# A change to a kernel

A Trainium2 kernel in Tile. Each change is traced through the code before it is run; then its result is given, and at the end why.

## The inputs

From the reference program:

~~~python
D_MODEL = 1024
BATCH = 1
SEQ = 1024
DEPTH = 1
SSM_D_INNER = D_MODEL
SSM_HEAD_DIM = 64
SSM_HEADS = SSM_D_INNER // SSM_HEAD_DIM
SSM_GROUPS = 4
SSM_D_STATE = 128
SSM_CONV = 4
SSM_CHUNK = 128
SSM_CONV_DIM = SSM_D_INNER + 2 * SSM_GROUPS * SSM_D_STATE
SB_HEAD_DIM = 128
SB_HEADS = 4
SB_QBLK = 128
NSA_HEAD_DIM = 64
NSA_Q_HEADS = 8
NSA_KV_HEADS = 2
CMP_STRIDE = 16
CMP_LEN = 2 * CMP_STRIDE
SEL_BLOCK = 64
N_SEL = 8
WINDOW = 512
NSA_QBLK = 32
D_FF = 11 * D_MODEL // 4
FFN_CONV = 3
NORM_EPS = 1e-6
NEG = -1e30
BIG = 1e30
IN_SPLIT_SIZES = (SSM_D_INNER, SSM_CONV_DIM, SSM_HEADS, 3 * SB_HEADS * SB_HEAD_DIM,
                  NSA_Q_HEADS * NSA_HEAD_DIM, 6 * NSA_KV_HEADS * NSA_HEAD_DIM, 3 * NSA_Q_HEADS, 3 * D_MODEL)
D_IN = sum(IN_SPLIT_SIZES)
kernel_name = "hybrid_ssd_stickbreak_nsa_block"
~~~

The reference program's inputs, by name, type and shape:

~~~text
x: float32 [1, 1024, 1024]
pre_mix_norm: float32 [1, 1024]
w_in: float32 [1, 1024, 9000]
ssm_conv_w: float32 [1, 4, 2048]
ssm_conv_b: float32 [1, 2048]
ssm_dt_bias: float32 [1, 16]
ssm_a_log: float32 [1, 16]
ssm_d: float32 [1, 16]
ssm_norm: float32 [1, 1024]
cmp_pos_k: float32 [1, 32, 64]
cmp_w1_k: float32 [1, 2048, 64]
cmp_w2_k: float32 [1, 64, 64]
cmp_pos_v: float32 [1, 32, 64]
cmp_w1_v: float32 [1, 2048, 64]
cmp_w2_v: float32 [1, 64, 64]
w_br_ssm: float32 [1, 1024, 1024]
w_br_sb: float32 [1, 512, 1024]
w_br_nsa: float32 [1, 512, 1024]
w_out: float32 [1, 1024, 1024]
post_mix_norm: float32 [1, 1024]
pre_ffn_norm: float32 [1, 1024]
ffn_w_up: float32 [1, 1024, 5632]
ffn_conv_w: float32 [1, 3, 5632]
ffn_conv_b: float32 [1, 5632]
ffn_w_down: float32 [1, 2816, 1024]
post_ffn_norm: float32 [1, 1024]
~~~

## The kernel

This version passes the check below. Parts that the changes do not touch are left out, as marked.

~~~python
import itertools
from contextlib import ExitStack
import numpy as np
import concourse.bass as bass
import concourse.tile as tile
from concourse import mybir
from concourse._compat import with_exitstack
F32 = mybir.dt.float32
R32 = mybir.dt.float32r
BF = mybir.dt.bfloat16
AF = mybir.ActivationFunctionType
OP = mybir.AluOpType
AX = mybir.AxisListType.X
PSUM = bass.MemoryType.PSUM
DRAM = bass.MemoryType.DRAM
T = 1024
DM = 1024
EPS = 1e-6
NEG = -1e30
# ... lines 20 to 22 left out
PV_PRE, PV_FFN, PV_SSM, PV_D, PV_CW, PV_CB, PV_FW, PV_FB, PV_PM, PV_PF = np.cumsum(
    [0, 8, 8, 8, 8, 64, 16, 132, 44, 8]).tolist()
PV_N = PV_PF + 8
C_ID, C_TI, C_MD, C_ME, C_TS, C_NT, C_NO = [128 * i for i in range(7)]
# ... lines 27 to 42 left out
    aug = np.zeros((2, 64, T), f)
# ... lines 44 to 64 left out
    add = np.where(valid, np.where(forced, f(1e30), f(0)), f(NEG)).astype(f)
# ... lines 66 to 69 left out
def layout(a):
# ... lines 71 to 92 left out
    wfm = units(w, np.concatenate(cols))
# ... lines 94 to 110 left out
    up = g["ffn_w_up"]
    dn = g["ffn_w_down"]
    dns = [units(dn[c * 128:(c + n) * 128], ar(DM)) for c, n in DOWN]
    out.update(
        xT=np.ascontiguousarray(x.T), wfm=wfm, pv=np.ascontiguousarray(pv),
# ... lines 116 to 118 left out
        w1=np.ascontiguousarray(np.stack([g["cmp_w1_k"], g["cmp_w1_v"]]).reshape(2, 32, 64, 64)
                                .transpose(0, 2, 1, 3)),
        w2=np.ascontiguousarray(np.stack([g["cmp_w2_k"], g["cmp_w2_v"]])),
        wb_ssm=units(g["w_br_ssm"], ar(DM)), wb_sb=units(g["w_br_sb"], ar(DM)),
        wb_nsa=units(g["w_br_nsa"], ar(DM)), wo=units(g["w_out"], ar(DM)),
# ... lines 124 to 132 stand in the diff
def trunk(ctx: ExitStack, tc: tile.TileContext, A: dict, outT: bass.AP, dbg=None):
# ... lines 134 to 141 stand in the diff
    dram = ctx.enter_context(tc.tile_pool(name="scratch", reuse_waits="tile", bufs=1, space=DRAM))
    wp = ctx.enter_context(tc.tile_pool(name="w", reuse_waits="tile", bufs=1))
    TABLE = "natural_log_exp_and_others"
    nc.scalar.preload_act_table_set(TABLE)
    tab = cp.tile([128, C_N], F32, name="tab")
    pv = cp.tile([128, PV_N], F32, name="pv")
    ones = cp.tile([128, 128], F32, name="ones")
    V.memset(ones, 1.0)
    ident = tab[:, C_ID:C_ID + 128]
    tri_i = tab[:, C_TI:C_TI + 128]
    rtab = cp.tile([128, 384], R32, name="rtab")
    tri_s_r, neg_tri_r, neg_one_r = [rtab[:, 128 * i:128 * (i + 1)] for i in range(3)]
    def rsqrt_mean(r, v, ps, n):
        V.tensor_scalar(v, ps, 1.0 / n, EPS, op0=OP.mult, op1=OP.add)
        act(r, v, AF.Ln)
        act(r, r, AF.Exp, scale=-0.5)
        V.tensor_tensor(v, v, r, op=OP.mult)
        V.tensor_tensor(v, v, r, op=OP.mult)
        V.tensor_scalar(v, v, -0.5, 1.5, op0=OP.mult, op1=OP.add)
        V.tensor_tensor(r, r, v, op=OP.mult)
    def sigmoid(dst, src):
        act(dst, src, AF.Exp, scale=-1.0)
        act(dst, dst, AF.Ln, bias=1.0)
        act(dst, dst, AF.Exp, scale=-1.0)
    def pvc(base, i, n=1):
        return pv[:, base + i:base + i + n]
    scr = {}
    def scratch(name, shape):
        scr[name] = dram.tile(shape, F32, name=name, tag=name)
        return scr[name]
    y_d = scratch("y_d", [16 * 128, T])
    g_d = scratch("g_d", [24 * 128, T])
# ... lines 174 to 187 stand in the diff
        out = []
        for h in halves:
            ps = pool.tile([128, 512], F32, name="dense", tag="dense")
            for k in range(nk):
                s = slice(k * 128, (k + 1) * 128)
                for a, b in ((hi, 0), (hi, 1), (lo, 0)):
# ... lines 194 to 199 stand in the diff
        n = len(taps) - 1
        act(o[:, hs(h)], ps, AF.Identity, bias=bias, scale=taps[0])
        if h == 0:
            V.tensor_copy(halo[:, :n], ps[:, 512 - n:])
        for d in range(1, n + 1):
            V.scalar_tensor_tensor(o[:, h * 512 + d:(h + 1) * 512], ps[:, :512 - d], taps[d],
                                   o[:, h * 512 + d:(h + 1) * 512], op0=OP.mult, op1=OP.add)
            if h == 1:
                V.scalar_tensor_tensor(o[:, 512:512 + d], halo[:, n - d:n], taps[d], o[:, 512:512 + d],
                                       op0=OP.mult, op1=OP.add)
# ... lines 210 to 213 left out
    psd = st1.enter_context(tc.tile_pool(name="psd", reuse_waits="tile", bufs=2, space=PSUM))
    psa = st1.enter_context(tc.tile_pool(name="psa", reuse_waits="tile", bufs=1, space=PSUM))
    def h_rhs(k, h):
        s = slice(h * 512, (h + 1) * 512)
        return h_hi[:, k, s], h_lo[:, k, s]
    PS_BUFS = dict(s=2, t=2, o=1, b=1)
    def ps_(tag, dt=F32):
        return psa.tile([128, 512], dt, name="ps_" + tag, tag=tag, bufs=PS_BUFS[tag])
    def ps_s():
        return ps_("s")
    def ps_t():
# ... lines 225 to 232 stand in the diff
    tmw = start.enter_context(tc.tile_pool(name="tm_w", side="right", reuse_waits="tile", bufs=1))
    n1 = ExitStack()
    n1p = n1.enter_context(tc.tile_pool(name="n1", side="right", reuse_waits="tile", bufs=1))
    def load_x(h):
        xs = []
        for k in range(8):
            x = n1p.tile([128, 512], F32, name=f"x{k}", bufs=2)
            nc.sync.dma_start(x, A["xT"][k * 128:(k + 1) * 128, hs(h)])
            xs.append(x)
        return xs
    def norm(h, xs):
        ps = psd.tile([128, 512], F32, name="dense", tag="dense")
        for k in range(8):
            sq = n1p.tile([128, 512], F32, name="sq", bufs=2)
# ... lines 247 to 255 left out
    def load_tm(ci):
        ws = []
        n = 2 * (TM_CHUNKS[ci][1] - TM_CHUNKS[ci][0])
        for p in range(4):
            raw = tmw.tile([128, 592], F32, name="traw", bufs=2)[:, :n]
            nc.sync.dma_start(raw, A[f"wtm{ci}"][p])
            hi = tmw.tile([128, 592], R32, name="thi", bufs=4)[:, :n]
            lo = tmw.tile([128, 592], R32, name="tlo", bufs=4)[:, :n]
# ... lines 264 to 272 left out
    nc.sync.dma_start(tab, A["c_tab"])
    norm(1, xs[1])
    n1.close()
    V.tensor_copy(rtab, tab[:, C_TS:C_TS + 384])
    U_CMP, U_SB, U_SSM, U_GATE = 0, 2, 14, 38
    def unit_steps(u, evict):
        w = load_w(A["wfm"][u], 1024)
        for h in range(2):
# ... lines 281 to 286 stand in the diff
        def take(self, n):
            for _ in itertools.islice(self.g, n):
                pass
        def rest(self):
# ... lines 291 to 307 stand in the diff
    nsa_stage(nc, tc, nsa, locals(), start)
    nsa.close()
    sb = ExitStack()
    sb_stage(nc, tc, sb, locals())
    sb.close()
# ... lines 313 to 322 left out
def nsa_stage(nc, tc, es, env, start):
    E = L(env)
    A, act, V, P, mm, tr, fl = E.A, E.act, E.V, E.P, E.mm, E.tr, E.fl
    ident, ps_s, ps_t, ps_o, ps_b, ps_tb = E.ident, E.ps_s, E.ps_t, E.ps_o, E.ps_b, E.ps_tb
    kp = es.enter_context(tc.tile_pool(name="nsa_k", reuse_waits="tile", bufs=1))
    qtm = kp.tile([128, 8, 512], F32, name="qtm")
    V1 = kp.tile([128, 8, 2, 2, 65], F32, name="V1")
    sg = kp.tile([128, 8, 24], F32, name="sg")
    KC = [kp.tile([128, 128], F32, name=f"KC{g}") for g in range(2)]
    VC = [kp.tile([128, 128], F32, name=f"VC{g}") for g in range(2)]
# ... lines 333 to 346 left out
    wk = early.enter_context(tc.tile_pool(name="nsa_w", side="right", reuse_waits="tile", bufs=1))
# ... lines 348 to 388 left out
        def evict(h, ps):
            for b in range(2):
                V.tensor_tensor(kk[b][:, :, h * 32:(h + 1) * 32], ps.rearrange("p (c l) -> p l c", l=16),
                                pos[:, s, b * 16:(b + 1) * 16, None].to_broadcast([128, 16, 32]), op=OP.add)
        for _ in E.unit_steps(E.U_CMP + s, evict):
# ... lines 394 to 401 left out
        pt = ps_b()
# ... lines 403 to 424 left out
    kg = es.enter_context(tc.tile_pool(name="nsa_kg", reuse_waits="tile", bufs=1))
    K1s = [[kg.tile([128, T], R32, name=f"K1_{g}_{a}") for a in range(2)] for g in range(2)]
    K2s = [[kg.tile([128, T], R32, name=f"K2_{g}_{a}") for a in range(2)] for g in range(2)]
# ... lines 428 to 432 left out
    def keys(g):
        K1, K2 = K1s[g], K2s[g]
# ... lines 435 to 453 left out
    nc.sync.dma_start(hv, bass.AP(tensor=A["hv"].tensor, offset=A["hv"].offset, ap=[[0, 128], [16, 2], [1, 16]]))
    dz = wk.tile([128, 8, 16], F32, name="dz")
    V.tensor_tensor(dz, dtr[:, :, 0:16], hv[:, 0:1, :].to_broadcast([128, 8, 16]), op=OP.add)
    da = wk.tile([128, 8, 16], F32, name="da")
    act(da, dz, AF.Abs)
    act(da, da, AF.Exp, scale=-1.0)
    act(da, da, AF.Ln, bias=1.0)
# ... lines 461 to 473 stand in the diff
    start.close()
    wk = es.enter_context(tc.tile_pool(name="nsa_q", reuse_waits="tile", bufs=2))
    def compressed(g, i):
        qs = qtm[:, i, g * 256:(g + 1) * 256]
        pq = ps_b()
        for a in range(2):
# ... lines 480 to 485 stand in the diff
        bias = wk.tile([128, 256], F32, name="cbias")
        nc.sync.dma_start(bias, A["c_bias"][g * 8 + i])
        p = wk.tile([128, 4, 64], F32, name="cp")
        pf = p.rearrange("p h n -> p (h n)")
        V.tensor_tensor(pf, ps, bias, op=OP.add)
        m4 = wk.tile([128, 8], F32, name="m4")
        V.tensor_reduce(m4[:, :4], p, axis=AX, op=OP.max)
        V.tensor_tensor(p, p, m4[:, :4, None].to_broadcast([128, 4, 64]), op=OP.subtract)
        act(pf, pf, AF.Exp)
        V.tensor_reduce(m4[:, 4:8], p, axis=AX, op=OP.add)
# ... lines 496 to 499 left out
        aug = wk.tile([128, 4, 32], BF, name="aug", bufs=3)
        P.memset(aug, 0.0)
        P.tensor_copy(aug[:, :, 0:3], qa[:, i, g * 4:(g + 1) * 4, :])
        if i >= 4:
            imp = wk.tile([128, 64], F32, name="imp")
            V.tensor_reduce(imp, p.rearrange("p h n -> p n h"), axis=AX, op=OP.add)
            im = wk.tile([128, 16], F32, name="im")
            iv = imp.rearrange("p (b r) -> p b r", r=4)
            V.tensor_reduce(im, iv, axis=AX, op=OP.add)
            V.tensor_tensor(im[:, 0:15], im[:, 0:15], iv[:, 1:16, 0], op=OP.add)
            V.tensor_tensor(im, im, fa[:, i, 0, :], op=OP.mult)
            V.tensor_tensor(im, im, fa[:, i, 1, :], op=OP.add)
            top = wk.tile([128, 8], F32, name="top")
            V.max(top, im)
            left = wk.tile([128, 16], F32, name="left")
# ... lines 515 to 536 stand in the diff
            tr(p1[:, h * 128:(h + 1) * 128], qd[:, h].rearrange("p a d -> p (a d)"), ident)
# ... lines 538 to 553 stand in the diff
                parts = [(lo, hi)] if hi - lo <= 512 else [(lo, lo + (hi - lo) // 256 * 128),
                                                          (lo + (hi - lo) // 256 * 128, hi)]
                for n, (c0, c1) in enumerate(parts):
                    pm = ps_t()
                    w = c1 - c0
                    edge = a == 1 and i >= 4 and c0 == lo
                    last = c1 == hi
                    mm(pm[:, :w], Q1[0:96, h * 128:(h + 1) * 128], K1[a][0:96, c0:c1], start=True,
                       stop=not (edge or last))
                    if edge:
                        mm(pm[:, 0:128], ident_b, mask_e, start=False, stop=not last)
# ... lines 565 to 570 stand in the diff
        MM = wk.tile([128, 4, 32], BF, name="MM")
        P.memset(MM, 0.0)
# ... lines 573 to 594 stand in the diff
                                channel_multiplier=-1)
            elif a == 1 and kb == i - 4:
# ... lines 597 to 660 stand in the diff
    A, act, V, P, mm, tr, fl = E.A, E.act, E.V, E.P, E.mm, E.tr, E.fl
    ident, ps_s, ps_t, ps_o, ps_b = E.ident, E.ps_s, E.ps_t, E.ps_o, E.ps_b
    hd = es.enter_context(tc.tile_pool(name="sb_h", reuse_waits="tile", bufs=2))
    wk = es.enter_context(tc.tile_pool(name="sb_w", reuse_waits="tile", bufs=2))
    def project(h, res):
        q_hi = hd.tile([128, T], R32, name="q_hi")
        q_lo = hd.tile([128, T], R32, name="q_lo")
        k_hi = hd.tile([128, T], R32, name="k_hi")
        k_lo = hd.tile([128, T], R32, name="k_lo")
        v = hd.tile([128, 8, 128], F32, name="v")
        res.extend((q_hi, q_lo, k_hi, k_lo, v))
# ... lines 672 to 679 left out
        def ev_v(c, ps):
            vT = hd.tile([128, 512], F32, name="vT")
            act(vT, ps, AF.Copy)
            pt = E.psd.tile([128, 512], F32, name="dense", tag="dense")
# ... lines 684 to 689 left out
    def chain(h, c, ps_z, ps_out, q_hi, q_lo, k_hi, k_lo, v):
        def tl(nm, dt=F32, bufs=None):
            return wk.tile([128, 512], dt, name=nm, tag=f"{nm}{c}", bufs=bufs)
        po = ps_out()
# ... lines 694 to 696 left out
        for kb in range(top, -1, -1):
            j = kb - 4 * c
            c0 = min(max(j, 0) * 128, 256)
            qs = slice(c * 512 + c0, (c + 1) * 512)
            ks = slice(kb * 128, (kb + 1) * 128)
            dg = slice(c0, (j + 1) * 128)
            def strict(x):
                if j >= 0:
                    P.affine_select(x[:, dg], x[:, dg], pattern=[[1, (j + 1) * 128 - c0]], compare_op=OP.is_ge,
                                    fill=0.0, base=c0 - 128 * j - 1, channel_multiplier=-1)
            pz = ps_z()
# ... lines 708 to 723 left out
            if kb > 0:
                if kb == top:
                    P.memset(R[:, :c0], 0.0)
                    P.tensor_copy(R[:, c0:], a[:, c0:])
                else:
                    P.tensor_tensor(R[:, c0:], R[:, c0:], a[:, c0:], op=OP.add)
                Rs = (tl("r_hi", R32), tl("r_lo", R32))
                act(Rs[0], R, AF.Copy)
                V.tensor_tensor(Rs[1], R, fl(Rs[0]), op=OP.subtract)
            yield
            act(a[:, c0:], pz[:, c0:], AF.Exp)
# ... lines 735 to 741 stand in the diff
        gens = [chain(h, 1, ps_s, ps_o, *qkv), chain(h, 0, ps_t, ps_b, *qkv)]
        n = m = 0
        while gens:
            for x in list(gens):
                if len(gens) == 2 and x is gens[1] and n % 2:
                    continue
                if next(x, 0) == 0:
                    gens.remove(x)
                m += 1
                if m % SB_FILL == 0:
                    fill.take(1)
            n += 1
    st = [[] for _ in range(4)]
    E.Fill(project(0, st[0])).rest()
    g0, g1 = N_GATES
    cut = [g0 + (g1 - g0) * n // 4 for n in range(5)]
    for h in range(4):
        more = [project(h + 1, st[h + 1])] if h < 3 else []
        fill = E.Fill(*more, E.gates(cut[h], cut[h + 1]))
        attend(h, fill, *st[h])
        fill.rest()
def ssd_stage(nc, tc, es, env):
    E = L(env)
    A, act, V, P, mm, tr, fl = E.A, E.act, E.V, E.P, E.mm, E.tr, E.fl
    ident, ps_s, ps_t, ps_o, ps_b, pvc = E.ident, E.ps_s, E.ps_t, E.ps_o, E.ps_b, E.pvc
    gi = es.enter_context(tc.tile_pool(name="ssd_g", reuse_waits="tile", bufs=2))
    wk = es.enter_context(tc.tile_pool(name="ssd_w", reuse_waits="tile", bufs=2))
    tri_i = E.tri_i
    def silu(dst, src, tmp):
        E.sigmoid(tmp, src)
        V.tensor_tensor(dst, src, tmp, op=OP.mult)
    def project(q, res):
        for u in range(6):
            o = gi.tile([128, T], F32, name=f"ssm{u}")
            res.append(o)
            if u < 4:
                cu = q * 4 + u
                halo = wk.tile([128, 4], F32, name="halo")
            def evict(h, ps):
                x = o[:, E.hs(h)]
                if u < 4:
                    E.conv(o, h, ps, [pvc(PV_CW, 4 * cu + 3 - d) for d in range(4)], pvc(PV_CB, cu), halo)
                tmp = wk.tile([128, 512], F32, name="ssm_t")
                silu(x, x if u < 4 else ps, tmp)
            yield from E.unit_steps(E.U_SSM + 6 * q + u, evict)
    def scan(q, fill, x0, x1, B, C, z0, z1):
# ... lines 788 to 790 left out
        hs = slice(4 * q, 4 * q + 4)
        tb = tri_i[:, None, :].to_broadcast([128, 4, 128])
        def front(c):
# ... lines 794 to 801 left out
            pt = ps_t()
# ... lines 803 to 809 left out
            cb = wk.tile([128, 128], F32, name="cb")
            V.tensor_tensor(cb, pt[:, 384:512], tri_i, op=OP.mult)
            W = wk.tile([128, 4, 128], F32, name="W")
# ... lines 813 to 820 left out
        def back(c, cs, xdt, W, Bt, xe):
# ... lines 822 to 827 left out
            if c < 7:
# ... lines 829 to 832 left out
                else:
                    V.tensor_tensor(state, state, E.eend[:, c, hs, None].to_broadcast([128, 4, 64]), op=OP.mult)
                    V.tensor_tensor(sf, sf, pst, op=OP.add)
            po = ps_o()
            for h in range(4):
                o = po[(h % 2) * 64:(h % 2 + 1) * 64, (h // 2) * 128:(h // 2 + 1) * 128]
                mm(o, xdt[:, h, :], W[:, h, :], start=h < 2, stop=c == 0, skip_group_check=True)
            if c > 0:
                yf = yi.rearrange("p h d -> p (h d)")
                for n in range(2):
                    ns = slice(n * 128, (n + 1) * 128)
                    mm(po[:, ns], yf[:, ns], ident, start=False, stop=True, skip_group_check=True)
            for n in range(2):
                V.scalar_tensor_tensor(xs[n][:, cs], xs[n][:, cs], pvc(PV_D, 2 * q + n), po[:, n * 128:(n + 1) * 128],
                                       op0=OP.mult, op1=OP.add)
        st = front(0)
        for c in range(8):
            new = front(c + 1) if c < 7 else None
            back(*st)
            fill.take(SSD_FILL)
            st = new
        for n in range(2):
            V.tensor_tensor(xs[n], xs[n], zs[n], op=OP.mult)
            act(zs[n], xs[n], AF.Square)
        P.tensor_tensor(z0, z0, z1, op=OP.add)
        for h in range(2):
            s = slice(h * 512, (h + 1) * 512)
            ps = ps_s()
            mm(ps, E.ones, z0[:, s], start=True, stop=True)
            E.rsqrt_mean(z1[:, s], z0[:, s], ps, 256)
        for n in range(2):
            V.scalar_tensor_tensor(xs[n], xs[n], pvc(PV_SSM, 2 * q + n), z1, op0=OP.mult, op1=OP.mult)
            r0 = (2 * q + n) * 128
            nc.sync.dma_start(E.y_d[r0:r0 + 128, :], xs[n])
    st = [[] for _ in range(4)]
    E.Fill(project(0, st[0])).rest()
    g1 = N_GATES[1]
    cut = [g1 + (24 - g1) * n // 4 for n in range(5)]
    for q in range(4):
        more = [project(q + 1, st[q + 1])] if q < 3 else []
        fill = E.Fill(*more, E.gates(cut[q], cut[q + 1]))
        scan(q, fill, *st[q])
        fill.rest()
def tail_stage(nc, tc, es, env):
    E = L(env)
    A, act, V, P, mm, tr, fl, pvc = E.A, E.act, E.V, E.P, E.mm, E.tr, E.fl, E.pvc
    load_w, fm_unit = E.load_w, E.fm_unit
# ... lines 880 to 887 stand in the diff
    hs = E.hs
    br = ExitStack()
    yp = br.enter_context(tc.tile_pool(name="y", reuse_waits="tile", bufs=9))
    bt = br.enter_context(tc.tile_pool(name="br", reuse_waits="tile", bufs=2))
    def load_y(k):
        raw = bt.tile([128, T], F32, name="yraw")
        nc.sync.dma_start(raw, E.y_d[k * 128:(k + 1) * 128, :])
        hi = yp.tile([128, T], R32, name="yhi")
        lo = yp.tile([128, T], R32, name="ylo")
        act(hi, raw, AF.Copy)
        V.tensor_tensor(lo, raw, fl(hi), op=OP.subtract)
        return hi, lo
    part = {}
    for n, (br_i, k0, nk, src) in enumerate(((2, 12, 4, "wb_nsa"), (1, 8, 4, "wb_sb"), (0, 0, 8, "wb_ssm"))):
        ys = [load_y(k0 + k) for k in range(nk)]
        for j in range(8):
            pss = fm_unit(psd, load_w(A[src][j], nk * 128), lambda k, h: [y[:, hs(h)] for y in ys[k]], nk)
            e = bt.tile([128, T], F32, name="ge")
            nc.sync.dma_start(e, E.g_d[(br_i * 8 + j) * 128:(br_i * 8 + j + 1) * 128, :])
            for h in range(2):
# ... lines 908 to 914 left out
                elif n == 2:
                    P.tensor_tensor(b, part[h, j], b, op=OP.add)
                    hi, lo = mix[h, j] = hi_t(), lo_t()
                    act(hi, b, AF.Copy)
                    V.tensor_tensor(lo, b, fl(hi), op=OP.subtract)
    br.close()
    op = ExitStack()
    ow = op.enter_context(tc.tile_pool(name="ow", reuse_waits="tile", bufs=2))
    for h in range(2):
        o = ow.tile([128, 8, 512], F32, name="o")
        ss = ow.tile([128, 512], F32, name="oss")
        def sumsq(j, src):
            if j == 0:
                act(ss, src, AF.Square)
# ... lines 929 to 935 stand in the diff
            r = ow.tile([128, 512], F32, name="orstd")
            E.rsqrt_mean(r, ss, ps, DM)
            return r
        for j in range(8):
            ps, = fm_unit(psd, load_w(A["wo"][j], 1024), lambda k, _: mix[h, k], 8, halves=(h,))
            act(o[:, j, :], ps, AF.Copy)
# ... lines 942 to 1000 stand in the diff
            for k in range(nf):
                for n, (a, b) in enumerate(((hi, 0), (hi, 1), (lo, 0))):
                    mm(ps[:, :W], a[:, k * 128:(k + 1) * 128], ms[k][b][:, s], start=k == 0 and n == 0,
# ... lines 1004 to 1024 stand in the diff
    arrays = layout(inputs)
    arrays.update(consts())
    nc = bacc.Bacc("TRN2", target_bir_lowering=False, num_devices=1)
    A = {k: nc.dram_tensor("in_" + k, v.shape, mybir.dt.from_np(v.dtype), kind="ExternalInput").ap()
         for k, v in arrays.items()}
    outT = nc.dram_tensor("out_0_dram", (DM, T), F32, kind="ExternalOutput").ap()
    with tile.TileContext(nc) as tc:
        trunk(tc, A, outT)
    r = run_bass_kernel_spmd(nc, [{"in_" + k: v for k, v in arrays.items()}], core_ids=[0])
    return np.ascontiguousarray(r.results[0]["out_0_dram"].T)[None]
~~~

## The check

Each version is built for the chip and then run in the instruction-level simulator with its race detector on. The run must end, and the outputs must be finite and agree with the reference within bounds. A version can fail by a data race, a semaphore race, a deadlock, NaN or inf, wrong values, a read of memory that it has not written, or a refusal by the build. The simulator fills memory that was never written with NaN and refuses most reads of bytes that still belong to an earlier tile. Tile gives a tile its slot at its first write; tiles of one tag take their slots in the order in which the code first writes them, while other ready work may be reordered; a deadlock over slots is found when the kernel is built. The race detector takes semaphore waits and drains, with what follows from them, as order. Queue order serves between TensorE's matmuls and transposes, except in the row-tile case below; on another engine it does not order a compute instruction's write after an earlier compute instruction's read, whatever the distance. It also counts as data races, when nothing orders them, two engines on one PSUM bank and 32-partition quadrant, reads included; two matmuls from different row tiles of one tiling mode into one bank and quadrant; and two Pool instructions in which different Q7 cores both read or both write the same 16 partitions, the cores being counted from each operand's start partition. A wait on an engine's compute instruction covers its earlier compute instructions. Most reads of SBUF or PSUM bytes last written under another tensor's name are refused, padding included.

## Change 1, to the kernel above

~~~diff
--- before.py
+++ after.py
@@ -124,9 +124,12 @@
         wup=units(up, fch), **{f"wdn{i}": d for i, d in enumerate(dns)})
     return out
 TM_CHUNKS = [(0, 256), (256, 512), (512, 768), (768, 1064)]
-DOWN = [(0, 4), (4, 4), (8, 4), (12, 4), (16, 4), (20, 2)]
-N_GATES = (12, 17)
-NSA_FILL = (2, 2, 2, 2, 2, 1, 1, 0)
+DOWN = [(0, 4), (4, 4), (8, 4), (12, 4), (16, 2), (18, 4)]
+LAST = [(0, 512), (512, 768), (768, 1024)]
+N_GATES = (10, 16)
+NSA_FILL = (2, 0)
+NSA_SLOTS = 9
+NSA_LAG = 2
 SB_FILL = 3
 SSD_FILL = 2
 @with_exitstack
@@ -134,8 +137,13 @@
     nc = tc.nc
     act = nc.scalar.activation
     V, P = nc.vector, nc.gpsimd
-    mm = nc.tensor.matmul
-    tr = nc.tensor.transpose
+    in_order = [False]
+    def pe(f):
+        def g(*a, **k):
+            i = f(*a, **k)
+            return tc.keep_in_program_order(i) if in_order[0] else i
+        return g
+    mm, tr = pe(nc.tensor.matmul), pe(nc.tensor.transpose)
     def fl(ap):
         return ap.bitcast(F32)
     cp = ctx.enter_context(tc.tile_pool(name="const", reuse_waits="tile", bufs=1))
@@ -174,14 +182,12 @@
     x1_d = scratch("x1_d", [DM, T])
     if dbg is not None:
         dbg.update(scr)
-    def load_w(src, n, bufs=2, pool=None, raws=2):
-        pool = pool or wp
-        raw = pool.tile([128, n], F32, name="wraw", bufs=raws)
+    def load_w(src, n, tiles=None):
+        raw = wp.tile([128, n], F32, name="wraw", bufs=2)
         nc.sync.dma_start(raw, src)
-        hi = pool.tile([128, n], R32, name="whi", bufs=bufs)
-        lo = pool.tile([128, n], R32, name="wlo", bufs=bufs)
+        hi, lo = tiles or (wp.tile([128, n], R32, name="whi", bufs=2), wp.tile([128, n], R32, name="wlo", bufs=2))
         act(hi, raw, AF.Copy)
-        P.tensor_tensor(lo, raw, fl(hi), op=OP.subtract)
+        (V if tiles else P).tensor_tensor(lo, raw, fl(hi), op=OP.subtract)
         return hi, lo
     def fm_unit(pool, w, rhs, nk, halves=(0, 1)):
         hi, lo = w
@@ -194,6 +200,15 @@
                     mm(ps, a[:, s], rhs(k, h)[b], start=k == 0 and a is hi and b == 0, stop=k == nk - 1 and a is lo)
             out.append(ps)
         return out
+    def half_unit(pool, w, rhs, nk, h, out):
+        ps = pool.tile([128, 512], F32, name="dense", tag="dense")
+        out.append(ps)
+        hi, lo = w
+        for k in range(nk):
+            s = slice(k * 128, (k + 1) * 128)
+            for a, b in ((hi, 0), (hi, 1), (lo, 0)):
+                mm(ps, a[:, s], rhs(k, h)[b], start=k == 0 and a is hi and b == 0, stop=k == nk - 1 and a is lo)
+            yield
     def hs(h):
         return slice(h * 512, (h + 1) * 512)
     def conv(o, h, ps, taps, bias, halo):
@@ -225,8 +240,8 @@
         return ps_("t")
     def ps_o():
         return ps_("o")
-    def ps_b():
-        return ps_("b")
+    def ps_b(dt=F32):
+        return ps_("b", dt)
     def ps_tb():
         return ps_("t", BF)
     start = ExitStack()
@@ -281,6 +296,12 @@
             ps, = fm_unit(psd, w, h_rhs, 8, halves=(h,))
             evict(h, ps)
             yield
+    def fine_steps(u, evict):
+        w = load_w(A["wfm"][u], 1024)
+        for h in range(2):
+            out = []
+            yield from half_unit(psd, w, h_rhs, 8, h, out)
+            evict(h, out[0])
     class Fill:
         def __init__(self, *gens):
             self.g = itertools.chain(*gens)
@@ -291,17 +312,18 @@
             for _ in self.g:
                 pass
     gp = st1.enter_context(tc.tile_pool(name="gp", reuse_waits="tile", bufs=2))
-    def gates(j0, j1):
+    def gates(j0, j1, steps=unit_steps):
         for j in range(j0, j1):
             def evict(h, ps):
                 e = gp.tile([128, 512], F32, name="gate_e")
                 sigmoid(e, ps)
                 nc.sync.dma_start(g_d[j * 128:(j + 1) * 128, hs(h)], e)
-            yield from unit_steps(U_GATE + j, evict)
+            yield from steps(U_GATE + j, evict)
     keep = st1.enter_context(tc.tile_pool(name="keep", reuse_waits="tile", bufs=1))
     dt_t = keep.tile([128, 8, 16], F32, name="dt_t")
     dta_hi = keep.tile([128, 8, 16], R32, name="dta_hi")
     dta_lo = keep.tile([128, 8, 16], R32, name="dta_lo")
+    dta = keep.tile([128, 8, 16], F32, name="dta")
     eac = keep.tile([128, 8, 16], F32, name="eac")
     eend = keep.tile([128, 8, 16], F32, name="eend")
     nsa = ExitStack()
@@ -461,13 +483,8 @@
     V.scalar_tensor_tensor(E.dt_t, dz, 0.0, da, op0=OP.max, op1=OP.add)
     ea = wk.tile([128, 16], F32, name="ea")
     act(ea, hv[:, 1, :], AF.Exp)
-    dta = wk.tile([128, 8, 16], F32, name="dta")
+    dta = E.dta
     V.scalar_tensor_tensor(dta, E.dt_t, -1.0, ea[:, None, :].to_broadcast([128, 8, 16]), op0=OP.mult, op1=OP.mult)
-    df = dta.rearrange("p c h -> p (c h)")
-    for lhs, dst in ((E.tri_i, E.eac), (E.ones, E.eend)):
-        ps = ps_b()
-        mm(ps[:, :128], lhs, df, start=True, stop=True)
-        act(dst.rearrange("p c h -> p (c h)"), ps[:, :128], AF.Exp)
     V.tensor_copy(E.dta_hi, dta)
     V.tensor_tensor(E.dta_lo, dta, fl(E.dta_hi), op=OP.subtract)
     early.close()
@@ -480,6 +497,7 @@
             tr(pq[:, a * 128:(a + 1) * 128], qs[:, a * 128:(a + 1) * 128], ident)
         qT = wk.tile([128, 2, 128], F32, name="qT", bufs=1)
         act(qT.rearrange("p a b -> p (a b)"), pq[:, :256], AF.Copy)
+        yield
         ps = pq[:, 256:]
         for a in range(2):
             mm(ps[:, a * 128:(a + 1) * 128], qT[:, a, :], KC[g], start=True, stop=True)
@@ -515,22 +533,24 @@
             V.match_replace(left, in_to_replace=top, in_values=im, imm_value=-3e38)
             V.tensor_tensor(left, left, im, op=OP.is_equal)
             V.tensor_scalar(aug[:, :, 3:19], left[:, None, :].to_broadcast([128, 4, 16]), NEG, None, op0=OP.mult)
+        for _ in range(3):
+            yield
         pt = ps_b()
         for a in range(2):
             tr(pt[:, a * 128:(a + 1) * 128], pf[:, a * 128:(a + 1) * 128], ident)
         pT = wk.tile([128, 2, 128], F32, name="pT", bufs=1)
         act(pT.rearrange("p a b -> p (a b)"), pt[:, :256], AF.Copy)
+        yield
         po = pt[:, 256:]
         for a in range(2):
             mm(po[:, a * 128:(a + 1) * 128], pT[:, a, :], VC[g], start=True, stop=True)
         y = wk.tile([128, 4, 64], F32, name="yacc", bufs=4)
         V.tensor_tensor(y, po.rearrange("p (h d) -> p h d", h=4),
                         sg[:, i, g * 4:(g + 1) * 4, None].to_broadcast([128, 4, 64]), op=OP.mult)
-        return g, i, qs, aug, y
-    def operands(g, i, qs, aug, y):
+        yield
         Q1 = wk.tile([128, 512], R32, name="Q1", bufs=3)
         Q2 = wk.tile([128, 512], R32, name="Q2", bufs=3)
-        p1 = ps_t()
+        p1 = ps_b()
         qd = wk.tile([128, 4, 2, 64], F32, name="qd", tag="qd", bufs=1)
         V.tensor_copy(qd, qs.rearrange("p (h d) -> p h d", h=4)[:, :, None, :].to_broadcast([128, 4, 2, 64]))
         for h in range(4):
@@ -538,16 +558,20 @@
         act(Q2, p1, AF.Copy)
         act(Q1[0:64, :], p1[0:64], AF.Copy)
         V.tensor_tensor(Q2[64:128, :], p1[64:128], fl(Q2[64:128, :]), op=OP.subtract)
-        p2 = ps_tb()
+        yield
+        yield
+        p2 = ps_b(BF)
         for h in range(4):
             tr(p2[64:96, h * 128:(h + 1) * 128], aug[:, h, :], ident_b)
         V.tensor_copy(Q1[64:96, :], p2[64:96])
-        return g, i, Q1, Q2, y
-    def maxima(g, i, Q1, Q2, y):
+        res[g, i] = Q1, Q2, y
+    def maxima(g, i):
         K1 = K1s[g]
+        Q1 = res[g, i][0]
         k0s = (0, max(0, i - 4))
         mx = wk.tile([128, 4, 2, 2], F32, name="mx")
         P.memset(mx, -3e38)
+        count = 0
         for h in range(4):
             for a in range(2):
                 lo, hi = k0s[a] * 128, (i + 1) * 128
@@ -565,6 +589,9 @@
                     if last:
                         mm(pm[:, w - 128:w], ident_b, mask_d, start=False, stop=True)
                     V.tensor_reduce(mx[:, h, a, n:n + 1], pm[:, :w], axis=AX, op=OP.max)
+                    count += 1
+                    if count % 2 == 0:
+                        yield
         m = wk.tile([128, 4, 2], F32, name="m")
         V.tensor_reduce(m, mx, axis=AX, op=OP.max)
         V.tensor_scalar(m, m, -1.0, None, op0=OP.mult)
@@ -573,22 +600,20 @@
         mv = MM[:, :, 0:4].rearrange("p h (a s) -> p h a s", a=2)
         V.tensor_copy(mv[:, :, :, 0], m)
         V.tensor_tensor(mv[:, :, :, 1], m, mv[:, :, :, 0], op=OP.subtract)
+        yield
         p3 = ps_tb()
         for h in range(4):
             tr(p3[96:128, h * 128:(h + 1) * 128], MM[:, h, :], ident_b)
         V.tensor_copy(Q1[96:128, :], p3[96:128])
-        return g, i, Q1, Q2, y
-    anchor = [None]
-    def attend(g, i, Q1, Q2, y):
-        K1, K2 = K1s[g], K2s[g]
-        k0s = (0, max(0, i - 4))
-        todo = []
-        def score(a, kb):
+    def attend():
+        run = []
+        def score(g, i, a, kb):
+            Q1, Q2, _ = res[g, i]
             pz = ps_s()
             ks = slice(kb * 128, (kb + 1) * 128)
-            anchor[0] = mm(pz, K1[a][:, ks], Q1, start=True, stop=False)
-            mm(pz, K2[a][:, ks], Q2, start=False, stop=True)
-            w = wk.tile([128, 4, 128], F32, name="wT", bufs=3)
+            mm(pz, K1s[g][a][:, ks], Q1, start=True, stop=False)
+            mm(pz, K2s[g][a][:, ks], Q2, start=False, stop=True)
+            w = wk.tile([128, 4, 128], F32, name="wT", bufs=4)
             act(w.rearrange("p h q -> p (h q)"), pz, AF.Exp)
             if kb == i:
                 P.affine_select(w, w, pattern=[[0, 4], [1, 128]], compare_op=OP.is_ge, fill=0.0, base=0,
@@ -597,64 +622,80 @@
                 P.affine_select(w, w, pattern=[[0, 4], [-1, 128]], compare_op=OP.is_ge, fill=0.0, base=-1,
                                 channel_multiplier=1)
             return w
-        def value(a, kb, w):
-            if kb == k0s[a]:
-                po[a] = ps_o()
-            mm(po[a][:65], V1[:, kb, a, g, :], w.rearrange("p h q -> p (h q)"), start=(kb == k0s[a]),
-               stop=(kb == i))
+        def value(w, g, i, a, kb):
+            k0 = max(0, i - 4) if a else 0
+            if kb == k0:
+                po[0] = ps_o()
+            mm(po[0][:65], V1[:, kb, a, g, :], w.rearrange("p h q -> p (h q)"), start=(kb == k0), stop=(kb == i))
             if kb == i:
-                oT[a] = wk.tile([128, 512], F32, name="oT", bufs=2)
-                act(oT[a][:65], po[a][:65], AF.Copy)
-        def merge(a):
+                oT = wk.tile([128, 512], F32, name="oT", bufs=2)
+                act(oT[:65], po[0][:65], AF.Copy)
+                later.append((1, lambda: merge(oT, g, i, a)))
+        def merge(oT, g, i, a):
+            y = res[g, i][2]
             pb = ps_s()
             pbv = pb[:, :4 * 66].rearrange("p (h d) -> p h d", h=4)
             for h in range(4):
-                tr(pbv[:, h, 0:65], oT[a][:65, h * 128:(h + 1) * 128], ident[:65, :65])
+                tr(pbv[:, h, 0:65], oT[:65, h * 128:(h + 1) * 128], ident[:65, :65])
             f = wk.tile([128, 4], F32, name="of")
             V.reciprocal(f, pbv[:, :, 64])
             V.tensor_tensor(f, f, sg[:, i, (a + 1) * 8 + g * 4:(a + 1) * 8 + (g + 1) * 4], op=OP.mult)
             o = wk.tile([128, 4, 64], F32, name="ob")
             V.tensor_tensor(o, pbv[:, :, 0:64], f[:, :, None].to_broadcast([128, 4, 64]), op=OP.mult)
             V.tensor_tensor(y, y, o, op=OP.add)
-        po, oT = {}, {}
-        blocks = [(a, kb) for a in range(2) for kb in range(k0s[a], i + 1)]
-        n0 = i + 1
-        ws = []
-        for n, (a, kb) in enumerate(blocks):
-            ws.append(score(a, kb))
-            if n >= 1:
-                value(*blocks[n - 1], ws[n - 1])
-            if n == n0 + min(1, i):
-                merge(0)
-        value(*blocks[-1], ws[-1])
-        return g, i, y, lambda: merge(1)
-    def finish(g, i, y, merge):
-        merge()
-        pt = ps_s()
-        yf = y.rearrange("p h d -> p (h d)")
-        for a in range(2):
-            tr(pt[:, a * 128:(a + 1) * 128], yf[:, a * 128:(a + 1) * 128], ident)
-        yT = wk.tile([128, 2, 128], F32, name="yT", bufs=1)
-        act(yT.rearrange("p a b -> p (a b)"), pt[:, :256], AF.Copy)
-        r0 = (12 + 2 * g) * 128
-        nc.sync.dma_start(E.y_d[r0:r0 + 256, i * 128:(i + 1) * 128].rearrange("(a p) q -> p a q", p=128), yT)
+            if a == 1:
+                later.append((2, lambda: finish(g, i, y)))
+        def finish(g, i, y):
+            pt = ps_s()
+            yf = y.rearrange("p h d -> p (h d)")
+            for a in range(2):
+                tr(pt[:, a * 128:(a + 1) * 128], yf[:, a * 128:(a + 1) * 128], ident)
+            yT = wk.tile([128, 2, 128], F32, name="yT", bufs=1)
+            act(yT.rearrange("p a b -> p (a b)"), pt[:, :256], AF.Copy)
+            r0 = (12 + 2 * g) * 128
+            nc.sync.dma_start(E.y_d[r0:r0 + 256, i * 128:(i + 1) * 128].rearrange("(a p) q -> p a q", p=128), yT)
+        po, later, wait = [None], [], []
+        while True:
+            b = yield
+            now = [f for n, f in later if n == 0]
+            later[:] = [(n - 1, f) for n, f in later if n > 0]
+            wait.append(b and (score(*b), *b))
+            for f in now:
+                f()
+            b = yield
+            if len(wait) > NSA_LAG:
+                b = wait.pop(0)
+                if b:
+                    value(*b)
     order = [(g, i) for g in range(2) for i in range(8)]
-    fill = E.Fill(E.gates(0, N_GATES[0]))
-    ca, cb, cm = [], [], []
-    for n in range(-3, 16):
-        if n + 3 < 16:
-            ca.append(compressed(*order[n + 3]))
-        if 0 <= n + 2 < 16:
-            cb.append(operands(*ca.pop(0)))
-        if 0 <= n + 1 < 16:
-            cm.append(maxima(*cb.pop(0)))
-            if n == -1:
-                fill.take(4)
-        if n >= 0:
+    res = {}
+    fill = E.Fill(E.gates(0, N_GATES[0], E.fine_steps))
+    E.in_order[0] = True
+    att = attend()
+    next(att)
+    for n in range(-2, 17):
+        ga = compressed(*order[n + 2]) if 0 <= n + 2 < 16 else iter(())
+        gb = maxima(*order[n + 1]) if 0 <= n + 1 < 16 else iter(())
+        blocks = []
+        if 0 <= n < 16:
             g, i = order[n]
-            finish(*attend(*cm.pop(0)))
-            with tc.issue_after(anchor[0].ins):
-                fill.take(NSA_FILL[i])
+            blocks = [(g, i, a, kb) for a in range(2) for kb in range(max(0, i - 4) if a else 0, i + 1)]
+        slots = max(NSA_SLOTS, len(blocks)) if n < 16 else 6
+        blocks = [None] * (slots - len(blocks)) + blocks
+        for b in blocks:
+            att.send(b)
+            idle = next(ga, 0) == 0
+            idle = next(gb, 0) == 0 and idle
+            fill.take(NSA_FILL[0] if b is None else NSA_FILL[1] + idle)
+            next(att)
+        for _ in itertools.chain(ga, gb):
+            pass
+    df = E.dta.rearrange("p c h -> p (c h)")
+    for lhs, dst in ((E.tri_i, E.eac), (E.ones, E.eend)):
+        ps = ps_b()
+        mm(ps[:, :128], lhs, df, start=True, stop=True)
+        act(dst.rearrange("p c h -> p (c h)"), ps[:, :128], AF.Exp)
+    E.in_order[0] = False
     fill.rest()
 def sb_stage(nc, tc, es, env):
     E = L(env)
@@ -735,7 +776,7 @@
             strict(a)
             mm(po[:, c0:], v[:, kb, :], a[:, c0:], start=kb == top, stop=kb == 0, skip_group_check=True)
             yield
-        y = wk.tile([128, 512], F32, name="ysb", bufs=1)
+        y = wk.tile([128, 512], F32, name="ysb", bufs=2)
         act(y, po, AF.Copy)
         nc.sync.dma_start(E.y_d[(8 + h) * 128:(9 + h) * 128, c * 512:(c + 1) * 512], y)
     def attend(h, fill, *qkv):
@@ -880,8 +921,8 @@
     psd = es.enter_context(tc.tile_pool(name="psd2", reuse_waits="tile", bufs=6, space=PSUM))
     psn = es.enter_context(tc.tile_pool(name="psn", reuse_waits="tile", bufs=2, space=PSUM))
     mp = es.enter_context(tc.tile_pool(name="mixed", reuse_waits="tile", bufs=1))
-    def hi_t():
-        return mp.tile([128, 512], R32, name="hi", bufs=16)
+    def hi_t(dt=R32):
+        return mp.tile([128, 512], dt, name="hi", bufs=16)
     def lo_t(dt=R32):
         return mp.tile([128, 512], dt, name="lo", bufs=17)
     mix, h2 = {}, {}
@@ -929,7 +970,7 @@
             else:
                 sq = ow.tile([128, 512], F32, name="osq")
                 act(sq, src, AF.Square)
-                P.tensor_tensor(ss, ss, sq, op=OP.add)
+                V.tensor_tensor(ss, ss, sq, op=OP.add)
         def rstd():
             ps = psn.tile([128, 512], F32, name="psn", tag="psn")
             mm(ps, E.ones, ss, start=True, stop=True)
@@ -942,59 +983,103 @@
             sumsq(j, ps)
         r = rstd()
         for j in range(8):
-            x = ow.tile([128, 512], F32, name="ox")
+            x = ow.tile([128, 512], F32, name="ox", bufs=8)
             nc.sync.dma_start(x, A["xT"][j * 128:(j + 1) * 128, hs(h)])
             V.scalar_tensor_tensor(o[:, j, :], o[:, j, :], pvc(PV_PM, j), r, op0=OP.mult, op1=OP.mult)
             V.tensor_tensor(o[:, j, :], o[:, j, :], x, op=OP.add)
             sumsq(j, o[:, j, :])
             nc.sync.dma_start(E.x1_d[j * 128:(j + 1) * 128, hs(h)], o[:, j, :])
         r = rstd()
-        for j in range(8):
-            V.scalar_tensor_tensor(o[:, j, :], o[:, j, :], pvc(PV_FFN, j), r, op0=OP.mult, op1=OP.mult)
-            hi, lo = h2[h, j] = hi_t(), lo_t()
-            act(hi, o[:, j, :], AF.Copy)
-            V.tensor_tensor(lo, o[:, j, :], fl(hi), op=OP.subtract)
+        for j in range(9):
+            if j < 8:
+                i = V.scalar_tensor_tensor(o[:, j, :], o[:, j, :], pvc(PV_FFN, j), r, op0=OP.mult, op1=OP.mult)
+                tc.keep_in_program_order(i)
+                hi, lo = h2[h, j] = hi_t(), lo_t()
+                act(hi, o[:, j, :], AF.Copy)
+            if j > 0:
+                hi, lo = h2[h, j - 1]
+                if j % 2:
+                    P.tensor_tensor(lo, o[:, j - 1, :], fl(hi), op=OP.subtract)
+                else:
+                    tc.keep_in_program_order(V.tensor_tensor(lo, o[:, j - 1, :], fl(hi), op=OP.subtract))
     op.close()
     fw = es.enter_context(tc.tile_pool(name="ffn", reuse_waits="tile", bufs=1))
     acc = fw.tile([128, 8, T], F32, name="acc")
     def h2_rhs(k, h):
         return h2[h, k]
-    def up(f, s):
-        u = 2 * f + s
-        pss = fm_unit(psd, load_w(A["wup"][u], 1024), h2_rhs, 8)
-        o = fw.tile([128, T], F32, name=f"u{s}", bufs=2 - s)
-        halo = fw.tile([128, 4], F32, name="halo", bufs=2)
-        for h, ps in enumerate(pss):
-            E.conv(o, h, ps, [pvc(PV_FW, 3 * u + 2 - d) for d in range(3)], pvc(PV_FB, u), halo)
-        return o
+    def up_tiles():
+        return [(fw.tile([128, T], F32, name=f"u{s}", bufs=2), fw.tile([128, 4], F32, name="halo", bufs=4))
+                for s in range(2)]
+    def up(f, tiles, halves=(0, 1)):
+        for s, (o, halo) in enumerate(tiles):
+            u = 2 * f + s
+            w = load_w(A["wup"][u], 1024)
+            for h in halves:
+                ps, = fm_unit(psd, w, h2_rhs, 8, halves=(h,))
+                E.conv(o, h, ps, [pvc(PV_FW, 3 * u + 2 - d) for d in range(3)], pvc(PV_FB, u), halo)
+            if s == 0 and halves[-1] == 1:
+                act(o, o, AF.Gelu_apprx_tanh)
+        if halves[-1] == 0:
+            return
+        a, b = tiles[0][0], tiles[1][0]
+        V.tensor_tensor(a, a, b, op=OP.mult)
+        hi = fw.tile([128, T], R32, name="mhi", bufs=6)
+        lo = fw.tile([128, T], R32, name="mlo", bufs=6)
+        act(hi, a, AF.Copy)
+        V.tensor_tensor(lo, a, fl(hi), op=OP.subtract)
+        ms.append((hi, lo))
+    def down(ci, ms, also=None):
+        nf = DOWN[ci][1]
+        for j in range(8):
+            pss = fm_unit(psd, load_w(A[f"wdn{ci}"][j], nf * 128), lambda k, h: [m[:, hs(h)] for m in ms[k]], nf)
+            for h, ps in enumerate(pss):
+                if ci == 0:
+                    act(acc[:, j, hs(h)], ps, AF.Copy)
+                else:
+                    V.tensor_tensor(acc[:, j, hs(h)], acc[:, j, hs(h)], ps, op=OP.add)
+            if also:
+                also(j)
+    todo = None
+    last = len(DOWN) - 1
+    first = [up_tiles() for _ in range(2)]
+    for f, tiles in enumerate(first):
+        up(f, tiles, (0,))
     for ci, (f0, nf) in enumerate(DOWN):
         ms = []
         for f in range(f0, f0 + nf):
-            a = up(f, 0)
-            act(a, a, AF.Gelu_apprx_tanh)
-            b = up(f, 1)
-            V.tensor_tensor(a, a, b, op=OP.mult)
-            hi = fw.tile([128, T], R32, name="mhi", bufs=5)
-            lo = fw.tile([128, T], R32, name="mlo", bufs=5)
-            act(hi, a, AF.Copy)
-            V.tensor_tensor(lo, a, fl(hi), op=OP.subtract)
-            ms.append((hi, lo))
-        last = ci == len(DOWN) - 1
+            if f < len(first):
+                up(f, first[f], (1,))
+            else:
+                up(f, up_tiles())
+        if ci < last - 1:
+            down(ci, ms)
+        elif ci < last:
+            todo = ms
+    tc.keep_in_program_order(nc.scalar.preload_act_table_set(E.TABLE))
+    ws, x1s = [], []
+    down(last - 1, todo, lambda j: ws.append(load_w(A[f"wdn{last}"][j], 512, (hi_t(), lo_t()))))
+    for j in range(8):
+        x1s.append((hi_t(F32), lo_t(F32)))
+        for h in range(2):
+            nc.sync.dma_start(x1s[j][h], E.x1_d[j * 128:(j + 1) * 128, hs(h)])
+    nf = DOWN[last][1]
+    ended = None
+    def start_norm(s, ss):
+        W = s.stop - s.start
+        ps = psn.tile([128, 512], F32, name="psn", tag="psn")
+        mm(ps[:, :W], E.ones, ss[:, :W], start=True, stop=True)
+        r = fw.tile([128, T], F32, name="u1", bufs=2)
+        E.rsqrt_mean(r[:, :W], ss[:, :W], ps[:, :W], DM)
         for j in range(8):
-            if not last:
-                pss = fm_unit(psd, load_w(A[f"wdn{ci}"][j], nf * 128), lambda k, h: [m[:, hs(h)] for m in ms[k]], nf)
-                for h, ps in enumerate(pss):
-                    if ci == 0:
-                        act(acc[:, j, hs(h)], ps, AF.Copy)
-                    else:
-                        V.tensor_tensor(acc[:, j, hs(h)], acc[:, j, hs(h)], ps, op=OP.add)
-    tc.keep_in_program_order(nc.scalar.preload_act_table_set(E.TABLE))
-    NP = 4
-    W = T // NP
-    ws = [load_w(A[f"wdn{ci}"][j], nf * 128, bufs=8, pool=fw) for j in range(8)]
-    for q in range(NP):
-        s = slice(q * W, (q + 1) * W)
-        ss = fw.tile([128, W], F32, name="fss", bufs=2)
+            V.tensor_tensor(acc[:, j, s], acc[:, j, s], r[:, :W], op=OP.mult)
+            h = s.start // 512
+            x1 = x1s[j][h][:, s.start - h * 512:s.stop - h * 512]
+            (V if s.stop == T and j % 2 else P).tensor_tensor(x1, x1, acc[:, j, s], op=OP.add)
+            nc.sync.dma_start(E.outT[j * 128:(j + 1) * 128, s], x1)
+    for s0, s1 in LAST:
+        s = slice(s0, s1)
+        W = s1 - s0
+        ss = fw.tile([128, T], F32, name="u0", bufs=2)
         for j in range(8):
             ps = psd.tile([128, 512], F32, name="dense", tag="dense")
             hi, lo = ws[j]
@@ -1004,21 +1089,17 @@
                        stop=k == nf - 1 and n == 2)
             V.tensor_tensor(acc[:, j, s], acc[:, j, s], ps[:, :W], op=OP.add)
             if j == 0:
-                act(ss, acc[:, j, s], AF.Square)
+                act(ss[:, :W], acc[:, j, s], AF.Square)
             else:
-                sq = fw.tile([128, W], F32, name="fsq", bufs=2)
-                act(sq, acc[:, j, s], AF.Square)
-                P.tensor_tensor(ss, ss, sq, op=OP.add)
-        ps = psn.tile([128, 512], F32, name="psn", tag="psn")
-        mm(ps[:, :W], E.ones, ss, start=True, stop=True)
-        r = fw.tile([128, W], F32, name="frstd", bufs=2)
-        E.rsqrt_mean(r, ss, ps[:, :W], DM)
-        for j in range(8):
-            V.scalar_tensor_tensor(acc[:, j, s], acc[:, j, s], pvc(PV_PF, j), r, op0=OP.mult, op1=OP.mult)
-            x1 = fw.tile([128, W], F32, name="fx1", bufs=2)
-            nc.sync.dma_start(x1, E.x1_d[j * 128:(j + 1) * 128, s])
-            V.tensor_tensor(x1, x1, acc[:, j, s], op=OP.add)
-            nc.sync.dma_start(E.outT[j * 128:(j + 1) * 128, s], x1)
+                sq = fw.tile([128, 512], F32, name="fsq", bufs=2)
+                act(sq[:, :W], acc[:, j, s], AF.Square)
+                V.tensor_tensor(ss[:, :W], ss[:, :W], sq[:, :W], op=OP.add)
+            act(acc[:, j, s], acc[:, j, s], AF.Copy, scale=pvc(PV_PF, j))
+            if j == 3 and ended:
+                start_norm(*ended)
+                ended = None
+        ended = s, ss
+    start_norm(*ended)
 def kernel(**inputs):
     import concourse.bacc as bacc
     from concourse.bass_utils import run_bass_kernel_spmd
~~~

### Trace

**Step 1. The diff, hunk by hunk.**
- Constants: `DOWN` ends (16,2),(18,4); new `LAST`, `NSA_SLOTS = 9`, `NSA_LAG = 2`, `N_GATES = (10, 16)`.
- `mm`/`tr` are wrapped by `pe`, with program order when `in_order[0]` is set.
- `load_w` takes `tiles`; `half_unit` and `fine_steps` are new; `ps_b` takes a dtype; `gates` takes `steps`; `dta` moves to `keep`.
- NSA: `compressed` absorbs `operands`, in tag `b` (1 bank). `maxima` becomes a generator on tag `t`. `attend` becomes a coroutine with `wait` and `later`. The `eac`/`eend` matmuls move to the stage's end.
- `ysb` gets 2 bufs.
- Tail: `hi_t` dtype, `sumsq` on V, `ox` 8 bufs, split h2 loop, `up` by halves, `u1` 2, `halo` 4, `mhi`/`mlo` 6, last weights and x1 in tags `hi`/`lo`, new `start_norm`.

**Step 2. Names and shapes.** `E.in_order`, `E.fine_steps`, `E.dta` and `E.TABLE` are trunk locals set before `nsa_stage(... locals() ...)`. `layout` cuts `dns` from `DOWN`: 4·4+2+4 = 22 blocks. Index 5 has nf = 4, so `load_w(..., 512, (hi_t(), lo_t()))` matches the 512-column tiles.

**Step 3. Bank `b`, one slot.** Could `compressed` block itself across yields? `pq` is read last by `V.tensor_tensor(pf, ps, bias...)` before `pt` is written; `pt` is read last by the `y` multiply before `p1`; `p1` by the Q2 subtraction before `p2`. One `ga` runs at a time and is drained by `itertools.chain(ga, gb)`. Every reader is traced before the next first write, so PE in program order finds no cycle. `p2` writes partitions 64..95 and the same rows are read.

**Step 4. Tags `t`, `s`, `o`, `dense`.** `pm` and `p3` in `t` are each evacuated by V without later PE work. `pz`, `pb` and finish's `pt` share two `s` slots with the same property. `po` is copied by `act(oT[:65], po[0][:65])` before the next group's start. `half_unit` keeps one `dense` slot over its yields, and `evict` is traced before the next half is written. Two banks suffice.

**Step 5. SBUF rotation in NSA.** Order m: `compressed` at n = m-2, last score at n = m. `Q1`, `Q2`: orders m, m+1, m+2 live, 3 bufs. `yacc`: used until n = m+1, when m+3 is made: 4 live, 4 bufs. `wT`: after an append `wait` holds at most 3, below 4. `oT`: for i = 0 two are made in consecutive slots, merges follow two slots after each, and the next group comes later: 2 bufs suffice.

**Step 6. Does the coroutine deliver each block?** `next(att)` reaches the first `b = yield`; `send(b)` scores and stops at the second; the next `next(att)` runs the value half. Each slot therefore makes one append and, once `len(wait) > NSA_LAG`, one pop. First trips at n = -2: slot 1 leaves length 1, slot 2 leaves 2, slot 3 reaches 3 and pops. Steady state after a slot is 2 pending entries.

Middle trip, order (0,0): n = 0 has 9 slots, 7 None and two blocks. The a = 1 block is scored in slot 9 and valued in slot 2 of n = 1. Ample slots follow for its merge and finish.

**Step 7. The last trip.** At the end of n = 15, `wait` holds (1,7,1,6) and (1,7,1,7). At n = 16, `slots = ... else 6`, with no blocks, so six sends:
- slot 1: append None, length 3, pop kb 6, `value`.
- slot 2: pop kb 7 = i; `later.append((1, merge))`.
- slot 3: `now` selects n == 0, none; the entry becomes (0, merge).
- slot 4: merge is in `now`; `later[:]` is rebuilt first, then merge runs and appends `(2, finish)`.
- slot 5: (2) becomes (1).
- slot 6: (1) becomes (0). `now` was taken before the decrement, so finish is not in it.
The loop ends. Is there another resume? After n = 16 come only the drain of `ga`/`gb`, the `eac`/`eend` matmuls and `fill.rest()`, none of which resumes `att`. So finish(1, 7) never runs. With a lag of 1, everything would fall one slot earlier and finish would be in slot 6; the lag of 2 needs a seventh.

**Step 8. What the missing finish would write.** r0 = (12 + 2)·128 = 1792, so the DMA into `E.y_d[1792:2048, 896:1024]` is absent. Other printed writers: SSD writes rows (2q+n)·128, at most blocks 0..7; SB writes `(8 + h) * 128`, blocks 8..11. NSA blocks 14 and 15 come only from finish with g = 1, whose other calls cover columns below 896. No line writes these bytes.

The reader: `(2, 12, 4, "wb_nsa")` makes `load_y(12..15)`, and `nc.sync.dma_start(raw, E.y_d[k * 128:(k + 1) * 128, :])` takes all 1024 columns. For k = 14 and 15 the last 128 were never written. They then pass through `act(hi, raw, AF.Copy)` and the branch matmuls, and would carry NaN into the last tokens.

**Step 9. Tail space.** Per partition, KiB: acc 32, u0 and u1 16, mhi and mlo 48, fsq 4, hi 32, lo 34, w 24, constants about 7: near 197 plus small halos. The Trainium skill's SBUF page gives about 208 usable, so this fits. In `ow`: 32 + 12 + 16 = 60 beside 66 + 24 + 7, lower.

**Step 10. Tail rotations.** `todo` (2) and the last `ms` (4) make 6 live `mhi`. Tag `hi`: after all `up` calls, 8 weights and 8 x1 tiles take 16 slots; `lo` uses 16 of 17. `first` holds two `u0`, two `u1`, four `halo`, matching bufs. `ss` number 3 reuses number 1, whose `start_norm` was traced at j == 3 of the second part. For (512, 768), h = 1 and the x1 slice is 0:256. These close by their lines.

**Step 11. Engine rules.** GpSimd's new work, the h2 `lo` subtraction and the x1 addition, has SBUF operands only. Scale `pvc(PV_PF, j)` is a [128,1] pointer, legal for ACTIVATE. The moved `dta` is written before both copies and before the `df` matmuls.

**Step 12. Weighing.** No build refusal or deadlock was found in the printed lines. The missing finish(1,7) holds on every schedule. It is met first as the tail's read of unwritten `y_d` bytes; NaN in the outputs is the consequence if the read itself is let through. Forecast: a read of never-written memory.

Verdict before the run: it reads memory that it has not written, or goes out of bounds (chance of passing: 4 in 100).

### Result

The version produced NaN or inf.

~~~text
NonfiniteError: y_d_69 has 16384 nan elements, 12.5%
~~~

## Trying a fix

Step 7 found this fault: finish(1, 7) needs a seventh resume. The message fits step 8: 16384 is the 128 by 128 block never stored in `y_d`, and 12.5% is its share of a 128 by 1024 read. The repair must supply that slot on trip 16.

~~~diff
--- before.py
+++ after.py
@@ -681,5 +681,5 @@
             g, i = order[n]
             blocks = [(g, i, a, kb) for a in range(2) for kb in range(max(0, i - 4) if a else 0, i + 1)]
-        slots = max(NSA_SLOTS, len(blocks)) if n < 16 else 6
+        slots = max(NSA_SLOTS, len(blocks)) if n < 16 else 7
         blocks = [None] * (slots - len(blocks)) + blocks
         for b in blocks:
~~~

With seven slots, the entry for finish is at count 0 after slot 6 and is taken into `now` in slot 7, so the last columns of blocks 14 and 15 are stored. Earlier orders finish in slot 7 of trips with at least nine slots. The extra slot also takes two filler steps, which `fill.rest()` would otherwise run, and adds no tile. The remaining risk is a race or wrong values that the early stop hid in the rewritten tail. Chance of passing: 88 in 100.

The patched version passed the check.

The run confirms that a seventh slot cures the fault: `finish` runs for order (1, 7) and its store is made. It gives up nothing of the change. The slot's two filler steps are now traced while `in_order[0]` is set, so their matmuls are kept in program order, which `fill.rest()` would not have done; the cure does not rest on that order. The forecast's "adds no tile" is false: the slot lets `finish` trace one more `pt` and one more `yT`, both in existing tags. No other printed place shows the slip. The patched version was not run on a chip.

## Why change 1 failed

A coroutine's countdown advances only when the coroutine is resumed, so work still queued when the resumes stop is silently dropped. The rule comes from the code: `now` is taken before the counts are lowered. Before the change, `finish(*attend(*cm.pop(0)))` called the store directly for each order. A chip would be harmed too: the NSA result of g = 1 for the last 128 tokens would be absent, and whatever DRAM held would be used (not run).

The trace in hindsight. The cause was reached. Step 7 decided it, by counting the six resumes of n = 16 and finding finish left at count 0; recounted, it holds, and so does step 8 on the bytes left without a writer. The result settles the doubt in step 12, whether the unwritten bytes would be refused as such or show as NaN: they were reported as NaN in `y_d_69`, so the kind of failure that step 12 and the verdict forecast, a refused read of never-written memory, is not the one reported. The patched version passed with one slot more, which agrees with the "seventh" that step 7 asked for. Step 9 rests partly on left-out lines, since "constants about 7" includes the unprinted `C_N`; the runs settle that the build accepted the space.

To carry over. When a software pipeline becomes a coroutine with a lag and a countdown queue, run the final drain by hand, slot by slot, with the lag in the count, and check that the last deferred piece of work runs before the resumes stop.
